# A change to a kernel

A Trainium2 kernel in Tile. Each change is traced through the code before it is run; then its result is given, and at the end why.

## The inputs

From the reference program:

~~~python
D_MODEL = 2048
BATCH = 1
SEQ = 256
DEPTH = 2
GRID_W = 64
CTX_LEN = 256
N_MLA_HEADS = 8
Q_RANK = 512
KV_RANK = 256
QK_NOPE = 128
QK_ROPE = 64
V_HEAD = 128
QK_HEAD = QK_NOPE + QK_ROPE
ATTN_SCALE = QK_HEAD ** -0.5
MLA_IN = Q_RANK + KV_RANK + QK_ROPE
MLA_OUT = N_MLA_HEADS * V_HEAD
Q_BLOCK = 128
ROPE_AXIS = QK_ROPE // 2
ROPE_FREQS = ROPE_AXIS // 2
ROPE_THETA = 10000.0
POOL_WIDTH = D_MODEL // 2
POOL_WINDOWS = (2, 4, 8, 16)
POOL_GROUPS = len(POOL_WINDOWS)
POOL_GROUP = POOL_WIDTH // POOL_GROUPS
IN_WIDTH = MLA_IN + POOL_WIDTH
EVEN_MIX_WIDTH = MLA_OUT + POOL_WIDTH
FOURIER_GROUPS = 4
FOURIER_GROUP = D_MODEL // FOURIER_GROUPS
D_FF = 4 * D_MODEL
EPS = 1e-6
N_EVEN = (DEPTH + 1) // 2
N_ODD = DEPTH // 2
kernel_name = 'hybrid_mla_pool_fourier_dit'
_drawn_inputs = setup_inputs
def setup_inputs(seed: int = 0) -> dict:
    key = jax.random.key(seed)
    ks = jax.random.split(key, 20)
    def nrm(k, shape, scale):
        return jax.random.normal(k, shape, jnp.float32) * scale
    return {
        'x': nrm(ks[0], (BATCH, SEQ, D_MODEL), 1.0),
        'c': nrm(ks[1], (BATCH, D_MODEL), 1.0),
        'ctx': nrm(ks[2], (BATCH, CTX_LEN, D_MODEL), 1.0),
        'c_ctx': nrm(ks[3], (D_MODEL,), 1.0),
        'w_mod': nrm(ks[4], (DEPTH, D_MODEL, 6 * D_MODEL), 0.5 * D_MODEL ** -0.5),
        'b_mod': nrm(ks[5], (DEPTH, 6 * D_MODEL), 0.02),
        'norm1': 1.0 + nrm(ks[6], (DEPTH, D_MODEL), 0.05),
        'norm2': 1.0 + nrm(ks[7], (DEPTH, D_MODEL), 0.05),
        'w_in': nrm(ks[8], (N_EVEN, D_MODEL, IN_WIDTH), D_MODEL ** -0.5),
        'q_norm': 1.0 + nrm(ks[9], (N_EVEN, Q_RANK), 0.05),
        'w_uq': nrm(ks[10], (N_EVEN, Q_RANK, N_MLA_HEADS * QK_HEAD), Q_RANK ** -0.5),
        'kv_norm': 1.0 + nrm(ks[11], (N_EVEN, KV_RANK), 0.05),
        'w_ukv': nrm(ks[12], (N_EVEN, KV_RANK, N_MLA_HEADS * (QK_NOPE + V_HEAD)), KV_RANK ** -0.5),
        'w_pool': nrm(ks[13], (N_EVEN, POOL_GROUPS, POOL_GROUP, POOL_GROUP), POOL_GROUP ** -0.5),
        'pool_scale': 1.0 + nrm(ks[14], (N_EVEN, POOL_WIDTH), 0.1),
        'w_out_even': nrm(ks[15], (N_EVEN, EVEN_MIX_WIDTH, D_MODEL), EVEN_MIX_WIDTH ** -0.5),
        'w_out_odd': nrm(ks[16], (N_ODD, D_MODEL, D_MODEL), D_MODEL ** -0.5),
        'w_mlp1': nrm(ks[17], (DEPTH, D_MODEL, D_FF), D_MODEL ** -0.5),
        'w_mlp2': nrm(ks[18], (DEPTH, D_FF, D_MODEL), D_FF ** -0.5),
        'final_norm': 1.0 + nrm(ks[19], (D_MODEL,), 0.05),
    }
def setup_inputs(seed=0):
    import zlib
    import numpy as np
    out = dict(_drawn_inputs(seed))
    spreads = {}
    factors = {'ctx': 5.174,
     'norm1': 3.855,
     'q_norm': 8.0,
     'w_uq': 2.997,
     'kv_norm': 8.0,
     'pool_scale': 2.755,
     'norm2': 4.68}
    for name, (base, spread) in spreads.items():
        noise = np.random.default_rng([zlib.crc32(name.encode()), seed]).standard_normal(out[name].shape)
        drawn = base * np.exp(spread * noise) if base else spread * noise
        out[name] = __import__('jax').numpy.asarray(drawn.astype(out[name].dtype))
    for name, factor in factors.items():
        out[name] = (out[name] * factor).astype(out[name].dtype)
    return out
~~~

## The kernel

This version passes the check below.

~~~python
import math
from contextlib import ExitStack
import numpy as np
import concourse.bass as bass
import concourse.tile as tile
from concourse import mybir
from concourse._compat import with_exitstack
F32 = mybir.dt.float32
F32R = mybir.dt.float32r
AF = mybir.ActivationFunctionType
ALU = mybir.AluOpType
AX = mybir.AxisListType
P = 128
T = 256
D = 2048
NB = D // P
DFF = 8192
NH = 8
NP = NH // 2
QR = 512
KVR = 256
EPS = 1e-6
SCALE = 192 ** -0.5
WINDOWS = (2, 4, 8, 16)
V_N1 = (0, 16)
V_N2 = (32, 48)
V_FN = 64
V_QN = 80
V_KN = 84
V_PS = 86
V_BM = (94, 190)
V_END = 286
@with_exitstack
def hybrid_dit(ctx: ExitStack, tc: tile.TileContext, xT, ctxT, c2, cb_in, vecs, wmod_s, wmod0, wmod1,
               w_q, w_kv, w_pl, w_uq, w_ukv, w_pool, w_oe, w_oo, w1, w2,
               rope, invc, ident_in, sel_in, dftc, dftn, out):
    nc = tc.nc
    cp = ctx.enter_context(tc.tile_pool(name="cp", bufs=1))
    wp = ctx.enter_context(tc.tile_pool(name="wp", bufs=3))
    mp = ctx.enter_context(tc.tile_pool(name="mp", bufs=2))
    hp = ctx.enter_context(tc.tile_pool(name="hp", bufs=3))
    ap = ctx.enter_context(tc.tile_pool(name="ap", bufs=42))
    sp = ctx.enter_context(tc.tile_pool(name="sp", bufs=10))
    tp = ctx.enter_context(tc.tile_pool(name="tp", bufs=4))
    pp = ctx.enter_context(tc.tile_pool(name="pp", bufs=6, space=bass.MemoryType.PSUM))
    pm = ctx.enter_context(tc.tile_pool(name="pm", bufs=2, space=bass.MemoryType.PSUM))
    def unit(name="u"):
        return ap.tile([P, 512], F32R, name=name, tag="a")
    def funit(name="fu"):
        return ap.tile([P, 512], F32, name=name, tag="a")
    def scr(name="s"):
        return sp.tile([P, T], F32, name=name, tag="s")
    def mmb(name="mm"):
        return pp.tile([P, 512], F32, name=name, tag="mm")
    def msb(name="ms"):
        return pm.tile([P, 512], F32, name=name, tag="ms")
    def tiny(n, name="t"):
        return tp.tile([P, 16], F32, name=name, tag=name)[:, :n]
    def mm(o, l, r, start, stop):
        nc.tensor.matmul(o, l, r, start=start, stop=stop, skip_group_check=True)
    def load(src, n=2048):
        w = wp.tile([P, 2048], F32, name="W", tag="W")
        nc.sync.dma_start(w[:, :n], src)
        return w
    def split(w, lo, n):
        h = hp.tile([P, 1024], F32R, name="H", tag="H")
        l = hp.tile([P, 1024], F32R, name="L", tag="L")
        nc.scalar.copy(h[:, :n], w[:, lo:lo + n])
        nc.vector.tensor_tensor(l[:, :n], w[:, lo:lo + n], h.bitcast(F32)[:, :n], ALU.subtract)
        return h, l
    def weights(src, nk, nn):
        w = load(src, nk * nn)
        per = max(1, 1024 // nn)
        got = []
        for k in range(0, nk, per):
            h, l = split(w, k * nn, min(per, nk - k) * nn)
            for i in range(min(per, nk - k)):
                got.append((h[:, i * nn:(i + 1) * nn], l[:, i * nn:(i + 1) * nn]))
        return got
    def split_act(u, src, n=T):
        nc.scalar.copy(u[:, :n], src)
        nc.vector.tensor_tensor(u[:, n:2 * n], src, u.bitcast(F32)[:, :n], ALU.subtract)
    def gather(ps):
        b = scr("b")
        nc.scalar.copy(b, ps[:, T:])
        s = scr("g")
        nc.vector.tensor_tensor(s, ps[:, :T], b, ALU.add)
        return s
    def mod_tile(src, col):
        w = mp.tile([P, 2048], F32, name="M", tag="M")
        nc.sync.dma_start(w, src)
        nc.vector.scalar_tensor_tensor(w, w, 1.0, cb, ALU.mult, ALU.mult, accum_out=col)
    c2s = cp.tile([P, 32], F32, name="c2s")
    nc.sync.dma_start(c2s, c2)
    vec = cp.tile([P, V_END], F32, name="vec")
    nc.sync.dma_start(vec, vecs)
    eps = cp.tile([P, 1], F32, name="eps")
    nc.gpsimd.memset(eps, EPS)
    ones = {}
    for n in (D, QR, KVR):
        ones[n] = cp.tile([P, P], F32, name=f"ones{n}")
        nc.gpsimd.memset(ones[n], 1.0 / n)
    ident = cp.tile([P, P], F32, name="ident")
    nc.sync.dma_start(ident, ident_in)
    sel = cp.tile([P, 2], F32, name="sel")
    nc.sync.dma_start(sel, sel_in)
    cb = cp.tile([P, D], F32, name="cb")
    ropet = cp.tile([P, 2, T], F32, name="ropet")
    invt = cp.tile([P, 4, T], F32, name="invt")
    x = cp.tile([P, NB, T], F32, name="x")
    mods = [cp.tile([P, 6, NB], F32, name=f"mods{l}") for l in range(2)]
    cmod = cp.tile([P, 2, NB], F32, name="cmod")
    def column(i):
        return vec[:, i:i + 1]
    csil = cp.tile([P, 2, NB], F32, name="csil")
    nc.scalar.activation(csil.rearrange("p a b -> p (a b)"), c2s, AF.Silu)
    cstf = funit("cstf").rearrange("p (k s) -> p k s", s=32)
    nc.gpsimd.memset(cstf, 0.0)
    nc.vector.tensor_copy(cstf[:, :, 0], csil[:, 0])
    nc.vector.tensor_copy(cstf[:, :, 1], csil[:, 1])
    cst = [ap.tile([P, 4, P], F32R, name=f"cst{i}", tag="a") for i in range(4)]
    for i in range(4):
        nc.gpsimd.memset(cst[i].bitcast(F32), 0.0)
        for s in range(2):
            nc.scalar.copy(cst[i][:, :, s], csil[:, s, 4 * i:4 * i + 4])
            nc.vector.tensor_tensor(cst[i][:, :, 2 + s], csil[:, s, 4 * i:4 * i + 4],
                                    cst[i].bitcast(F32)[:, :, s], ALU.subtract)
    def start_mod(ng, which):
        row = mmb("mrow")
        for kt in range(4):
            w = load(wmod_s[which * 4 + ng, kt])
            for lo, n in ((0, 1024), (1024, 512)):
                h, l = split(w, lo, n)
                for i in range(n // 512):
                    kb = lo // 512 + i
                    mm(row, cst[kt][:, kb, :], h[:, i * 512:(i + 1) * 512], kt == 0 and kb == 0, False)
                    mm(row, cst[kt][:, kb, :], l[:, i * 512:(i + 1) * 512], False, False)
            mm(row[:32], cstf[:, 4 * kt + 3, :], w[:, 1536:], False, kt == 3)
        rs = funit("rows")
        nc.scalar.copy(rs, row)
        tr = msb("mtr")
        for j in range(4):
            mm(tr[:, 2 * j:2 * j + 2], rs[:, j * P:(j + 1) * P], sel, True, True)
        bias = vec[:, V_BM[0] + which * NB + 4 * ng:V_BM[0] + which * NB + 4 * ng + 4]
        trv = tr[:, :8].rearrange("p (j s) -> p j s", s=2)
        nc.vector.tensor_tensor(mods[0][:, which, 4 * ng:4 * ng + 4], trv[:, :, 0], bias, ALU.add)
        nc.vector.tensor_tensor(cmod[:, which, 4 * ng:4 * ng + 4], trv[:, :, 1], bias, ALU.add)
    def sumsq(acc, src, first):
        if first:
            nc.scalar.square(acc, src)
        else:
            q = scr("q")
            nc.scalar.square(q, src)
            nc.vector.tensor_tensor(acc, acc, q, ALU.add)
    def rstd(acc, n, w=T):
        ps = msb("var")
        mm(ps[:, :w], ones[n], acc, True, True)
        s = funit("sd")[:, :w]
        r = funit("rs")[:, :w]
        a = funit("nw")[:, :w]
        nc.scalar.activation(s, ps[:, :w], AF.Sqrt, bias=eps)
        nc.vector.reciprocal(r, s)
        nc.vector.tensor_tensor(a, r, r, ALU.mult)
        nc.vector.scalar_tensor_tensor(a, ps[:, :w], EPS, a, ALU.add, ALU.mult)
        nc.vector.tensor_scalar(a, a, -0.5, 1.5, ALU.mult, ALU.add)
        nc.vector.tensor_tensor(r, r, a, ALU.mult)
        return r
    def modulated(src, r, scol, bcol):
        u = unit("h")
        t = scr("xr")
        nc.vector.tensor_tensor(t, src, r, ALU.mult)
        h = scr("hf")
        nc.scalar.activation(u[:, :T], t, AF.Identity, bias=bcol, scale=scol)
        nc.vector.tensor_scalar(h, t, scol, bcol, ALU.mult, ALU.add)
        nc.vector.tensor_tensor(u[:, T:], h, u.bitcast(F32)[:, :T], ALU.subtract)
        return u
    def scales(m, which, norm, lo=0, n=NB):
        v = m[:, which, lo:lo + n]
        nc.vector.scalar_tensor_tensor(v, v, 1.0, vec[:, norm + lo:norm + lo + n], ALU.add, ALU.mult)
    qa = [mmb(f"qa{i}") for i in range(2)]
    ka = [mmb(f"ka{i}") for i in range(3)]
    hx, hc = [], []
    rx = rc = None
    cx = []
    for ng in range(4):
        start_mod(ng, 1)
        if ng == 0:
            for i in range(4):
                nc.sync.dma_start(x[:, 4 * i:4 * i + 4], xT[:, 4 * i:4 * i + 4])
            for i in range(8):
                cx.append(funit("cx").rearrange("p (a b) -> p a b", b=T))
                nc.sync.dma_start(cx[i], ctxT[:, 2 * i:2 * i + 2])
            accx, accc = scr("acx"), scr("acc")
            for i in range(NB):
                sumsq(accx, x[:, i], i == 0)
            for i in range(NB):
                sumsq(accc, cx[i // 2][:, i % 2], i == 0)
            rx = cp.tile([P, T], F32, name="rx")
            rc = cp.tile([P, T], F32, name="rc")
            nc.vector.tensor_copy(rx, rstd(accx, D))
            nc.vector.tensor_copy(rc, rstd(accc, D))
        start_mod(ng, 0)
        scales(mods[0], 1, V_N1[0], 4 * ng, 4)
        scales(cmod, 1, V_N1[0], 4 * ng, 4)
        wkv = weights(w_kv[ng], 4, 384)
        wq = weights(w_q[ng], 4, 512)
        for i in range(4 * ng, 4 * ng + 4):
            hc.append(modulated(cx[i // 2][:, i % 2], rc, cmod[:, 1, i:i + 1], cmod[:, 0, i:i + 1]))
            hx.append(modulated(x[:, i], rx, mods[0][:, 1, i:i + 1], mods[0][:, 0, i:i + 1]))
        for kb in range(4):
            k = 4 * ng + kb
            h, l = wkv[kb]
            for j in range(3):
                js = slice(j * P, (j + 1) * P)
                for s, u in enumerate((hc[k], hx[k])):
                    o = ka[j][:, s * T:(s + 1) * T]
                    mm(o, h[:, js], u[:, :T], k == 0 and s == 0, False)
                    mm(o, h[:, js], u[:, T:], False, False)
                    mm(o, l[:, js], u[:, :T], False, k == NB - 1 and s == 1)
            h, l = wq[kb]
            for j in range(4):
                js = slice(j * P, (j + 1) * P)
                o = qa[j // 2][:, (j % 2) * T:(j % 2 + 1) * T]
                mm(o, h[:, js], hx[k][:, :T], k == 0 and j % 2 == 0, False)
                mm(o, h[:, js], hx[k][:, T:], False, False)
                mm(o, l[:, js], hx[k][:, :T], False, k == NB - 1 and j % 2 == 1)
    nc.sync.dma_start(ropet, rope)
    nc.sync.dma_start(invt, invc)
    nc.sync.dma_start(cb, cb_in)
    nc.scalar.activation(cb, cb, AF.Silu)
    acck = funit("acck")
    q = funit("kq")
    nc.scalar.square(acck, ka[0])
    nc.scalar.square(q, ka[1])
    nc.vector.tensor_tensor(acck, acck, q, ALU.add)
    rk = rstd(acck, KVR, 512)
    kvh, kvl = [], []
    for j in range(2):
        f = funit("kvf")
        nc.vector.scalar_tensor_tensor(f, ka[j], column(V_KN + j), rk, ALU.mult, ALU.mult)
        kvh.append(unit("kvh"))
        kvl.append(unit("kvl"))
        nc.scalar.copy(kvh[j], f)
        nc.vector.tensor_tensor(kvl[j], f, kvh[j].bitcast(F32), ALU.subtract)
    accq = scr("accq")
    for j in range(4):
        sumsq(accq, qa[j // 2][:, (j % 2) * T:(j % 2 + 1) * T], j == 0)
    rq = rstd(accq, QR)
    ql = []
    for j in range(4):
        f = scr("qf")
        nc.vector.scalar_tensor_tensor(f, qa[j // 2][:, (j % 2) * T:(j % 2 + 1) * T], column(V_QN + j), rq,
                                       ALU.mult, ALU.mult)
        ql.append(unit("ql"))
        split_act(ql[j], f)
    def rotary(s):
        r = scr("rot")
        nc.vector.stream_shuffle(r, s, list(range(16, 32)) + list(range(16)))
        nc.vector.tensor_tensor(s, s, ropet[:, 0], ALU.mult)
        nc.vector.tensor_tensor(r, r, ropet[:, 1], ALU.mult)
        nc.vector.tensor_tensor(s, s, r, ALU.add)
    krh, krl = unit("krh"), unit("krl")
    kr = scr("kr")
    nc.scalar.copy(kr, ka[2][:, T:])
    rotary(kr)
    nc.scalar.copy(krh[:, :T], ka[2][:, :T])
    nc.vector.tensor_tensor(krl[:, :T], ka[2][:, :T], krh.bitcast(F32)[:, :T], ALU.subtract)
    nc.scalar.copy(krh[:, T:], kr)
    nc.vector.tensor_tensor(krl[:, T:], kr, krh.bitcast(F32)[:, T:], ALU.subtract)
    def product(ps, wts, j, acts, first, last):
        js = slice(j * P, (j + 1) * P)
        n = len(wts)
        for k in range(n):
            h, l = wts[k]
            mm(ps, h[:, js], acts[k], first and k == 0, False)
            mm(ps[:, T:], l[:, js], acts[k][:, :T], False, last and k == n - 1)
    def narrow(o, wts, j, acts, first, last):
        js = slice(j * P, (j + 1) * P)
        n = len(wts)
        for k in range(n):
            h, l = wts[k]
            mm(o, h[:, js], acts[k][:, :T], first and k == 0, False)
            mm(o, h[:, js], acts[k][:, T:], False, False)
            mm(o, l[:, js], acts[k][:, :T], False, last and k == n - 1)
    def linear(src, kts, acts, evac, half=False, extra=None):
        if half:
            bank = [mmb() for _ in range(2)]
            ps = [bank[j // 2][:, (j % 2) * T:(j % 2 + 1) * T] for j in range(4)]
        else:
            ps = [mmb() for _ in range(4)]
        for i, kt in enumerate(kts):
            wts = weights(src(kt), 4, 512)
            if extra:
                extra()
            for k in (0, 2):
                first, last = i == 0 and k == 0, i == len(kts) - 1 and k == 2
                for j in range(4):
                    part = acts[4 * kt + k:4 * kt + k + 2]
                    if half:
                        narrow(ps[j], wts[k:k + 2], j, part, first and j % 2 == 0, last and j % 2 == 1)
                    else:
                        product(ps[j], wts[k:k + 2], j, part, first, last)
                    if last:
                        evac(j, ps[j])
    attn = []
    def project(pr):
        wuq = weights(w_uq[pr], 4, 384)
        wkv = weights(w_ukv[pr], 2, 512)
        qn, kn, vt = [], [], []
        ps = mmb("qn")
        pr_ = mmb("qr")
        narrow(pr_[:, :T], wuq, 2, ql, True, True)
        for j in range(2):
            o = ps[:, j * T:(j + 1) * T]
            narrow(o, wuq, j, ql, j == 0, j == 1)
            qn.append(unit("qn"))
        for j in range(2):
            split_act(qn[j], ps[:, j * T:(j + 1) * T])
        s = scr("qrs")
        nc.scalar.copy(s, pr_[:, :T])
        rotary(s)
        qr = unit("qr")
        split_act(qr, s)
        for j in range(2):
            js = slice(j * P, (j + 1) * P)
            ps = mmb("kn")
            for k in range(2):
                h, l = wkv[k]
                mm(ps, h[:, js], kvh[k], k == 0, False)
                mm(ps, h[:, js], kvl[k], False, False)
                mm(ps, l[:, js], kvh[k], False, k == 1)
            kh, kl = unit("knh"), unit("knl")
            nc.scalar.copy(kh, ps)
            nc.vector.tensor_tensor(kl, ps, kh.bitcast(F32), ALU.subtract)
            kn.append((kh, kl))
        for tb in range(2):
            ps = mmb("v")
            for half in range(2):
                ts = slice((2 * tb + half) * P, (2 * tb + half + 1) * P)
                o = ps[:, half * T:(half + 1) * T]
                for k in range(2):
                    h, l = wkv[k]
                    mm(o, kvh[k][:, ts], h[:, T:], k == 0 and half == 0, False)
                    mm(o, kvl[k][:, ts], h[:, T:], False, False)
                    mm(o, kvh[k][:, ts], l[:, T:], False, k == 1 and half == 1)
            vh, vl = unit("vh"), unit("vl")
            nc.scalar.copy(vh, ps)
            nc.vector.tensor_tensor(vl, ps, vh.bitcast(F32), ALU.subtract)
            vt.append((vh, vl))
        return qn, qr, kn, vt
    def attend(pr, proj):
        qn, qr, kn, vt = proj
        for j in range(2):
            rows = slice(j * 64, (j + 1) * 64)
            kh, kl = kn[j]
            pt = []
            for qb in range(2):
                qh, qlo = slice(qb * P, (qb + 1) * P), slice(T + qb * P, T + (qb + 1) * P)
                ps = mmb("sc")
                mm(ps, qn[j][:, qh], kh, True, False)
                mm(ps, qn[j][:, qh], kl, False, False)
                mm(ps, qn[j][:, qlo], kh, False, False)
                mm(ps, qr[rows, qh], krh[rows], False, False)
                mm(ps, qr[rows, qh], krl[rows], False, False)
                mm(ps, qr[rows, qlo], krh[rows], False, True)
                mx, sm, rs = tiny(1, "mx"), tiny(1, "sm"), tiny(1, "rc")
                nc.vector.reduce_max(mx, ps, axis=AX.X)
                nc.vector.tensor_scalar(mx, mx, -SCALE, None, ALU.mult)
                p = funit("p")
                nc.scalar.activation(p, ps, AF.Exp, bias=mx, scale=SCALE, accum_out=sm)
                nc.vector.reciprocal(rs, sm)
                nc.vector.tensor_scalar(p, p, rs, None, ALU.mult)
                pt.append(p)
            po = mmb("pv")
            for kk in range(2):
                tr = msb("tr")
                for half in range(2):
                    for qb in range(2):
                        kb = 2 * kk + half
                        nc.tensor.transpose(tr[:, half * T + qb * P:half * T + (qb + 1) * P],
                                            pt[qb][:, kb * P:(kb + 1) * P], ident)
                for half in range(2):
                    u = unit("pu")
                    split_act(u, tr[:, half * T:(half + 1) * T])
                    vh, vl = vt[kk]
                    vs = slice(half * T + j * P, half * T + (j + 1) * P)
                    mm(po[:, :T], vh[:, vs], u[:, :T], kk == 0 and half == 0, False)
                    mm(po[:, :T], vh[:, vs], u[:, T:], False, False)
                    mm(po[:, :T], vl[:, vs], u[:, :T], False, kk == 1 and half == 1)
            o = unit("at")
            split_act(o, po[:, :T])
            attn.append(o)
    pooled = []
    def pool_in(half):
        us = []
        def evac(j, ps):
            pad = funit("pad")
            nc.gpsimd.memset(pad[:, :16], 0.0)
            nc.gpsimd.memset(pad[:, 16 + T:32 + T], 0.0)
            nc.scalar.copy(pad[:, 16:16 + T], ps)
            us.append(pad)
        linear(lambda kt: w_pl[half, kt], range(4), hx, evac, half=True)
        for j, pad in enumerate(us):
            g = 2 * half + j // 2
            w = WINDOWS[g]
            cur, lo, hi, d = pad, 0, 32 + T, 1
            while d < w:
                nxt = funit("win")
                a, b = (1, 0) if d == 1 else (d // 2, d // 2)
                lo, hi = lo + a, hi - b
                nc.vector.tensor_tensor(nxt[:, lo:hi], cur[:, lo - a:hi - a], cur[:, lo + b:hi + b], ALU.add)
                cur = nxt
                d *= 2
            m = scr("mean")
            nc.vector.tensor_tensor(m, cur[:, 16:16 + T], invt[:, g], ALU.mult)
            nc.vector.tensor_tensor(m, m, pad[:, 16:16 + T], ALU.subtract)
            u = unit("pl")
            split_act(u, m)
            pooled.append(u)
    mixed = []
    def pool_out():
        wts = weights(w_pool, 8, 256)
        for g in range(4):
            ps = mmb("po")
            for j in range(2):
                narrow(ps[:, j * T:(j + 1) * T], wts[2 * g:2 * g + 2], j, pooled[2 * g:2 * g + 2], j == 0, j == 1)
            for j in range(2):
                s = scr("ps")
                nc.scalar.mul(s, ps[:, j * T:(j + 1) * T], column(V_PS + 2 * g + j))
                u = unit("mx")
                split_act(u, s)
                mixed.append(u)
    class Mods:
        def __init__(self):
            self.todo = []
        def add(self, l, which, norm=None):
            src = wmod0[which - 2] if l == 0 else wmod1[which]
            for j in range(NB):
                self.todo.append((l, which, norm, j, src[j]))
        def step(self, n=1):
            for _ in range(n):
                if not self.todo:
                    return
                l, which, norm, j, src = self.todo.pop(0)
                mod_tile(src, mods[l][:, which, j:j + 1])
                if j == NB - 1:
                    v = mods[l][:, which]
                    b = V_BM[l] + which * NB
                    nc.vector.tensor_tensor(v, v, vec[:, b:b + NB], ALU.add)
                    if norm is not None:
                        scales(mods[l], which, norm)
    mq = Mods()
    mq.add(0, 2)
    mq.add(0, 4, V_N2[0])
    mq.add(0, 3)
    pj = project(0)
    pool_in(0)
    attend(0, pj)
    pj = project(1)
    pool_in(1)
    attend(1, pj)
    pj = project(2)
    pool_out()
    mq.step(4)
    attend(2, pj)
    pj = project(3)
    mq.step(4)
    attend(3, pj)
    mq.step(8)
    def residual(l, which, stats, half=False):
        def at(ng):
            def evac(j, ps):
                i = 4 * ng + j
                g = mods[l][:, which, i:i + 1]
                if not half:
                    t = scr("rt")
                    nc.scalar.mul(t, ps[:, T:], g)
                nc.vector.scalar_tensor_tensor(x[:, i], ps[:, :T], g, x[:, i], ALU.mult, ALU.add)
                if not half:
                    nc.vector.tensor_tensor(x[:, i], x[:, i], t, ALU.add)
                if stats is not None:
                    sumsq(stats, x[:, i], i == 0)
            return evac
        return at
    def renorm(acc, l, wsc, wsh):
        r = rstd(acc, D)
        return [modulated(x[:, i], r, mods[l][:, wsc, i:i + 1], mods[l][:, wsh, i:i + 1]) for i in range(NB)]
    def stat(name):
        return cp.tile([P, T], F32, name=name)
    acc = stat("acc0")
    ev = residual(0, 2, acc, True)
    feats = attn + mixed
    for ng in range(4):
        linear(lambda kt: w_oe[ng, kt], (2, 3, 0, 1), feats, ev(ng), half=True, extra=lambda: mq.step(2))
    mq.step(99)
    h = renorm(acc, 0, 4, 3)
    def mlp(l, h, acc, every):
        gate = residual(l, 5, acc)
        part = residual(l, 5, None)
        count = [0]
        def extra():
            count[0] += 1
            if count[0] <= NB or count[0] % every == 0:
                mq.step(1)
        for ch in range(4):
            hid = []
            def evac(j, ps):
                s = gather(ps)
                r, f = scr("rl"), scr("hd")
                nc.scalar.activation(r, s, AF.Relu)
                nc.vector.scalar_tensor_tensor(f, s, 0.0, r, ALU.max, ALU.mult)
                u = unit("hid")
                nc.scalar.square(u[:, :T], r)
                nc.vector.tensor_tensor(u[:, T:], f, u.bitcast(F32)[:, :T], ALU.subtract)
                hid.append(u)
            for ng in range(4):
                linear(lambda kt: w1[l, 4 * ch + ng, kt], range(4), h, evac, extra=extra)
            for ng in range(4):
                linear(lambda kt: w2[l, ch, ng, kt], range(4), hid, (gate if ch == 3 else part)(ng), extra=extra)
    mq.add(0, 5)
    mq.add(1, 1, V_N1[1])
    mq.add(1, 0)
    mq.add(1, 2)
    acc = stat("acc1")
    mlp(0, h, acc, 2)
    mq.step(99)
    mq.add(1, 4, V_N2[1])
    mq.add(1, 3)
    wc = load(dftc)
    cw = []
    for i in range(4):
        ch_, cl_ = unit("ch"), unit("cl")
        nc.scalar.copy(ch_, wc[:, i * 512:(i + 1) * 512])
        nc.vector.tensor_tensor(cl_, wc[:, i * 512:(i + 1) * 512], ch_.bitcast(F32), ALU.subtract)
        cw.append((ch_, cl_))
    wn = load(dftn, 1024)
    pos = []
    for i in range(4):
        u = unit("pos")
        split_act(u, wn[:, i * T:(i + 1) * T])
        pos.append(u)
    h = renorm(acc, 1, 1, 0)
    freq = []
    for g in range(4):
        st = []
        for th in range(2):
            hs, ls = slice(th * P, (th + 1) * P), slice(T + th * P, T + (th + 1) * P)
            ps = mmb("f1")
            for k in range(4):
                u = h[4 * g + k]
                wh, wl = cw[k]
                mm(ps, u[:, hs], wh, k == 0, False)
                mm(ps, u[:, hs], wl, False, False)
                mm(ps, u[:, ls], wh, False, k == 3)
            ah = hp.tile([P, 640], F32R, name="ah", tag="H")
            al = hp.tile([P, 640], F32R, name="al", tag="L")
            nc.scalar.copy(ah[:, :512], ps)
            nc.scalar.copy(ah[:, 513:640], ps[:, 1:P])
            nc.scalar.copy(ah[:, 512:513], ps[:, 256:257])
            nc.vector.tensor_tensor(al[:, :512], ps, ah.bitcast(F32)[:, :512], ALU.subtract)
            nc.vector.tensor_copy(al[:, 513:640], al.bitcast(F32)[:, 1:P])
            nc.vector.tensor_copy(al[:, 512:513], al.bitcast(F32)[:, 256:257])
            nc.vector.memset(ah.bitcast(F32)[:, 256:257], 0.0)
            nc.vector.memset(al.bitcast(F32)[:, 256:257], 0.0)
            st.append((ah, al))
        def stage2(o, lo, which, first):
            for th in range(2):
                ah, al = st[th]
                u = pos[2 * which + th]
                ls = slice(lo, lo + P)
                mm(o, ah[:, ls], u[:, :T], first and th == 0, False)
                mm(o, ah[:, ls], u[:, T:], False, False)
                mm(o, al[:, ls], u[:, :T], False, th == 1)
        p0, p1, pmx = mmb("p0"), mmb("p1"), mmb("pmx")
        stage2(p0[:, :T], 0, 0, True)
        stage2(p0[:, T:], 256, 1, False)
        stage2(pmx[:, :T], 512, 0, True)
        stage2(p1[:, :T], 128, 0, True)
        stage2(p1[:, T:], 384, 1, False)
        q0, q1 = scr("q0"), scr("q1")
        nc.scalar.copy(q0, p0[:, T:])
        nc.scalar.copy(q1, p1[:, T:])
        for a, b, op in ((p0, q0, ALU.subtract), (p1, q1, ALU.subtract), (pmx, q0, ALU.add), (p1, q1, ALU.add)):
            f = scr("ff")
            nc.vector.tensor_tensor(f, a[:, :T], b, op)
            u = unit("fr")
            split_act(u, f)
            freq.append(u)
    acc = stat("acc2")
    ev = residual(1, 2, acc)
    for ng in range(4):
        linear(lambda kt: w_oo[ng, kt], range(4), freq, ev(ng), extra=lambda: mq.step(2))
    mq.step(99)
    h = renorm(acc, 1, 4, 3)
    mq.add(1, 5)
    acc = stat("acc3")
    mlp(1, h, acc, 1)
    r = rstd(acc, D)
    for i in range(NB):
        o = scr("o")
        nc.vector.scalar_tensor_tensor(o, x[:, i], column(V_FN + i), r, ALU.mult, ALU.mult)
        nc.sync.dma_start(out[:, i], o)
def _cols(v):
    return v.reshape(-1, P).T
def _pack(w, nn=512, nk=4):
    k, n = w.shape
    t = w.reshape(k // (P * nk), nk, P, n // nn, nn).transpose(3, 0, 2, 1, 4)
    return np.ascontiguousarray(t).reshape(n // nn, k // (P * nk), P, nk * nn)
def _tables():
    n = np.arange(T)
    inv = 10000.0 ** (-2.0 * np.arange(16) / 32)
    inv = inv.astype(np.float32)
    ang = np.concatenate([np.tile((n // 64)[:, None].astype(np.float32) * inv, (1, 2)),
                          np.tile((n % 64)[:, None].astype(np.float32) * inv, (1, 2))], 1)
    sign = np.tile(np.repeat([-1.0, 1.0], 16), 2)
    rope = np.stack([np.tile(np.cos(ang).T, (2, 1)), np.tile((np.sin(ang) * sign).T, (2, 1))], 1)
    cnt = []
    for w in WINDOWS:
        lo, hi = np.clip(n - w // 2, 0, T), np.clip(n + w // 2, 0, T)
        cnt.append(1.0 / (hi - lo))
    invc = np.broadcast_to(np.stack(cnt)[None], (P, 4, T))
    c = np.arange(512)[:, None].astype(np.float64)
    k = np.arange(512)[None]
    dft = np.where(k <= 256, np.cos(2 * np.pi * ((c * k) % 512) / 512),
                   np.sin(2 * np.pi * ((c * (k - 256)) % 512) / 512))
    dftc = dft.reshape(4, P, 512).transpose(1, 0, 2).reshape(P, 2048)
    a = 2 * np.pi * (np.outer(n, n) % T) / T
    s = 1.0 / math.sqrt(T * 512)
    dftn = np.stack([np.cos(a) * s, np.sin(a) * s]).reshape(2, 2, P, T).transpose(2, 0, 1, 3).reshape(P, 1024)
    sel = np.zeros((P, 2))
    sel[:4] = [[1, 0], [0, 1], [1, 0], [0, 1]]
    return [np.ascontiguousarray(t, dtype=np.float32) for t in (rope, invc, np.eye(P), sel, dftc, dftn)]
def _layout(x, c, ctx, c_ctx, w_mod, b_mod, norm1, norm2, w_in, q_norm, w_uq, kv_norm, w_ukv,
            w_pool, pool_scale, w_out_even, w_out_odd, w_mlp1, w_mlp2, final_norm):
    a = {}
    a["xT"] = x[0].T.reshape(NB, P, T).transpose(1, 0, 2)
    a["ctxT"] = ctx[0].T.reshape(NB, P, T).transpose(1, 0, 2)
    a["c2"] = np.concatenate([_cols(c[0]), _cols(c_ctx)], 1)
    a["cb"] = np.broadcast_to(c, (P, D))
    a["vecs"] = np.concatenate([_cols(v) for v in (
        norm1[0], norm1[1], norm2[0], norm2[1], final_norm, q_norm[0], kv_norm[0], pool_scale[0],
        b_mod[0], b_mod[1])], 1)
    a["wmod_s"] = _pack(w_mod[0][:, :2 * D])
    a["wmod0"] = w_mod[0][:, 2 * D:].T.reshape(4, NB, P, D)
    a["wmod1"] = w_mod[1].T.reshape(6, NB, P, D)
    wi = w_in[0]
    a["w_q"] = _pack(wi[:, :512])[0]
    a["w_kv"] = _pack(np.concatenate([wi[:, 512:832], wi[:, 768:832]], 1), 384)[0]
    a["w_pl"] = _pack(wi[:, 832:])
    uq = w_uq[0].reshape(QR, NP, 2, 192)
    uq = np.concatenate([uq[..., :128].reshape(QR, NP, 256), uq[..., 128:].reshape(QR, NP, 128)], 2)
    a["w_uq"] = _pack(uq.reshape(QR, NP * 384), 384)[:, 0]
    ukv = w_ukv[0].reshape(KVR, NP, 2, 2, 128).transpose(0, 1, 3, 2, 4).reshape(KVR, NP * 512)
    a["w_ukv"] = _pack(ukv, 512, 2)[:, 0]
    a["w_pool"] = w_pool[0].reshape(8, P, 256).transpose(1, 0, 2).reshape(P, 2048)
    a["w_oe"] = _pack(w_out_even[0])
    f = np.arange(P)
    perm = np.concatenate([g * 512 + np.concatenate([f, P + f, np.where(f == 0, 256, 512 - f), 384 - f])
                           for g in range(4)])
    a["w_oo"] = _pack(w_out_odd[0][perm])
    a["w1"] = np.stack([_pack(w_mlp1[l]) for l in range(2)])
    a["w2"] = np.stack([np.stack([_pack(w_mlp2[l][i * D:(i + 1) * D]) for i in range(4)]) for l in range(2)])
    for name, t in zip(("rope", "invc", "ident", "sel", "dftc", "dftn"), _tables()):
        a[name] = t
    return {n: np.ascontiguousarray(t) for n, t in a.items()}
def kernel(**inputs):
    import concourse.bacc as _bacc
    from concourse.bass_utils import run_bass_kernel_spmd as _run
    arrays = _layout(**{n: np.asarray(t) for n, t in inputs.items()})
    nc = _bacc.Bacc("TRN2", target_bir_lowering=False, num_devices=1)
    args = [nc.dram_tensor(f"in_{n}", t.shape, mybir.dt.from_np(t.dtype), kind="ExternalInput").ap()
            for n, t in arrays.items()]
    args.append(nc.dram_tensor("out_t", (P, NB, T), F32, kind="ExternalOutput").ap())
    with tile.TileContext(nc) as tc:
        hybrid_dit(tc, *args)
    r = _run(nc, [{f"in_{n}": t for n, t in arrays.items()}], core_ids=[0])
    got = r.results[0]["out_t"].reshape(P, NB, T)
    return np.ascontiguousarray(got.transpose(1, 0, 2).reshape(D, T).T).reshape(1, T, D)
~~~

## The check

Each version is built for the chip and then run in the instruction-level simulator with its race detector on. The run must end, and the outputs must be finite and agree with the reference within bounds. A version can fail by a data race, a semaphore race, a deadlock, NaN or inf, wrong values, a read of memory that it has not written, or a refusal by the build. The simulator fills memory that was never written with NaN and refuses most reads of bytes that still belong to an earlier tile. Tile gives a tile its slot at its first write; tiles of one tag take their slots in the order in which the code first writes them, while other ready work may be reordered; a deadlock over slots is found when the kernel is built.

## Change 1, to the kernel above

~~~diff
--- before.py
+++ after.py
@@ -35,12 +35,14 @@
                w_q, w_kv, w_pl, w_uq, w_ukv, w_pool, w_oe, w_oo, w1, w2,
                rope, invc, ident_in, sel_in, dftc, dftn, out):
     nc = tc.nc
+    ctx.enter_context(tc.manual_schedule(engines={mybir.EngineType.SP}))
     cp = ctx.enter_context(tc.tile_pool(name="cp", bufs=1))
-    wp = ctx.enter_context(tc.tile_pool(name="wp", bufs=3))
+    wp = ctx.enter_context(tc.tile_pool(name="wp", bufs=4))
     mp = ctx.enter_context(tc.tile_pool(name="mp", bufs=2))
-    hp = ctx.enter_context(tc.tile_pool(name="hp", bufs=3))
-    ap = ctx.enter_context(tc.tile_pool(name="ap", bufs=42))
-    sp = ctx.enter_context(tc.tile_pool(name="sp", bufs=10))
+    hp = ctx.enter_context(tc.tile_pool(name="hp", bufs=4))
+    ap = ctx.enter_context(tc.tile_pool(name="ap", bufs=44))
+    sp = ctx.enter_context(tc.tile_pool(name="sp", bufs=8))
+    sq = ctx.enter_context(tc.tile_pool(name="sq", bufs=2))
     tp = ctx.enter_context(tc.tile_pool(name="tp", bufs=4))
     pp = ctx.enter_context(tc.tile_pool(name="pp", bufs=6, space=bass.MemoryType.PSUM))
     pm = ctx.enter_context(tc.tile_pool(name="pm", bufs=2, space=bass.MemoryType.PSUM))
@@ -94,19 +96,17 @@
     nc.sync.dma_start(c2s, c2)
     vec = cp.tile([P, V_END], F32, name="vec")
     nc.sync.dma_start(vec, vecs)
-    eps = cp.tile([P, 1], F32, name="eps")
-    nc.gpsimd.memset(eps, EPS)
+    one = cp.tile([P, P], F32, name="one")
+    nc.gpsimd.memset(one, 1.0)
     ones = {}
     for n in (D, QR, KVR):
-        ones[n] = cp.tile([P, P], F32, name=f"ones{n}")
+        ones[n] = cp.tile([P, 1], F32, name=f"ones{n}")
         nc.gpsimd.memset(ones[n], 1.0 / n)
     ident = cp.tile([P, P], F32, name="ident")
     nc.sync.dma_start(ident, ident_in)
     sel = cp.tile([P, 2], F32, name="sel")
     nc.sync.dma_start(sel, sel_in)
     cb = cp.tile([P, D], F32, name="cb")
-    ropet = cp.tile([P, 2, T], F32, name="ropet")
-    invt = cp.tile([P, 4, T], F32, name="invt")
     x = cp.tile([P, NB, T], F32, name="x")
     mods = [cp.tile([P, 6, NB], F32, name=f"mods{l}") for l in range(2)]
     cmod = cp.tile([P, 2, NB], F32, name="cmod")
@@ -114,6 +114,8 @@
         return vec[:, i:i + 1]
     csil = cp.tile([P, 2, NB], F32, name="csil")
     nc.scalar.activation(csil.rearrange("p a b -> p (a b)"), c2s, AF.Silu)
+    nc.sync.dma_start(cb, cb_in)
+    nc.scalar.activation(cb, cb, AF.Silu)
     cstf = funit("cstf").rearrange("p (k s) -> p k s", s=32)
     nc.gpsimd.memset(cstf, 0.0)
     nc.vector.tensor_copy(cstf[:, :, 0], csil[:, 0])
@@ -129,13 +131,15 @@
         row = mmb("mrow")
         for kt in range(4):
             w = load(wmod_s[which * 4 + ng, kt])
-            for lo, n in ((0, 1024), (1024, 512)):
+            wide = kt % 2
+            for lo, n in ((0, 1024), (1024, 512 if wide else 1024)):
                 h, l = split(w, lo, n)
                 for i in range(n // 512):
                     kb = lo // 512 + i
                     mm(row, cst[kt][:, kb, :], h[:, i * 512:(i + 1) * 512], kt == 0 and kb == 0, False)
                     mm(row, cst[kt][:, kb, :], l[:, i * 512:(i + 1) * 512], False, False)
-            mm(row[:32], cstf[:, 4 * kt + 3, :], w[:, 1536:], False, kt == 3)
+            if wide:
+                mm(row[:32], cstf[:, 4 * kt + 3, :], w[:, 1536:], False, kt == 3)
         rs = funit("rows")
         nc.scalar.copy(rs, row)
         tr = msb("mtr")
@@ -153,26 +157,30 @@
             nc.scalar.square(q, src)
             nc.vector.tensor_tensor(acc, acc, q, ALU.add)
     def rstd(acc, n, w=T):
+        nb = w // P
         ps = msb("var")
-        mm(ps[:, :w], ones[n], acc, True, True)
-        s = funit("sd")[:, :w]
-        r = funit("rs")[:, :w]
-        a = funit("nw")[:, :w]
-        nc.scalar.activation(s, ps[:, :w], AF.Sqrt, bias=eps)
+        for b in range(nb):
+            mm(ps[:, b:b + 1], acc[:, b * P:(b + 1) * P], ones[n][:, :1], True, True)
+        v, s, r, a = tiny(4, "va")[:, :nb], tiny(4, "sd")[:, :nb], tiny(4, "rr")[:, :nb], tiny(4, "nw")[:, :nb]
+        nc.vector.tensor_scalar(v, ps[:, :nb], EPS, None, ALU.add)
+        nc.scalar.activation(s, v, AF.Sqrt)
         nc.vector.reciprocal(r, s)
         nc.vector.tensor_tensor(a, r, r, ALU.mult)
-        nc.vector.scalar_tensor_tensor(a, ps[:, :w], EPS, a, ALU.add, ALU.mult)
+        nc.vector.tensor_tensor(a, a, v, ALU.mult)
         nc.vector.tensor_scalar(a, a, -0.5, 1.5, ALU.mult, ALU.add)
         nc.vector.tensor_tensor(r, r, a, ALU.mult)
-        return r
+        out = msb("rb")
+        for b in range(nb):
+            d = scr("dg")[:, :P]
+            nc.vector.tensor_scalar(d, ident, r[:, b:b + 1], None, ALU.mult)
+            mm(out[:, b * P:(b + 1) * P], one, d, True, True)
+        return out[:, :w]
     def modulated(src, r, scol, bcol):
         u = unit("h")
         t = scr("xr")
-        nc.vector.tensor_tensor(t, src, r, ALU.mult)
-        h = scr("hf")
-        nc.scalar.activation(u[:, :T], t, AF.Identity, bias=bcol, scale=scol)
-        nc.vector.tensor_scalar(h, t, scol, bcol, ALU.mult, ALU.add)
-        nc.vector.tensor_tensor(u[:, T:], h, u.bitcast(F32)[:, :T], ALU.subtract)
+        nc.vector.scalar_tensor_tensor(t, src, scol, r, ALU.mult, ALU.mult)
+        nc.scalar.activation(u[:, :T], t, AF.Identity, bias=bcol)
+        nc.vector.scalar_tensor_tensor(u[:, T:], t, bcol, u.bitcast(F32)[:, :T], ALU.add, ALU.subtract)
         return u
     def scales(m, which, norm, lo=0, n=NB):
         v = m[:, which, lo:lo + n]
@@ -180,60 +188,72 @@
     qa = [mmb(f"qa{i}") for i in range(2)]
     ka = [mmb(f"ka{i}") for i in range(3)]
     hx, hc = [], []
-    rx = rc = None
     cx = []
-    for ng in range(4):
-        start_mod(ng, 1)
-        if ng == 0:
-            for i in range(4):
-                nc.sync.dma_start(x[:, 4 * i:4 * i + 4], xT[:, 4 * i:4 * i + 4])
-            for i in range(8):
-                cx.append(funit("cx").rearrange("p (a b) -> p a b", b=T))
-                nc.sync.dma_start(cx[i], ctxT[:, 2 * i:2 * i + 2])
-            accx, accc = scr("acx"), scr("acc")
-            for i in range(NB):
-                sumsq(accx, x[:, i], i == 0)
-            for i in range(NB):
-                sumsq(accc, cx[i // 2][:, i % 2], i == 0)
-            rx = cp.tile([P, T], F32, name="rx")
-            rc = cp.tile([P, T], F32, name="rc")
-            nc.vector.tensor_copy(rx, rstd(accx, D))
-            nc.vector.tensor_copy(rc, rstd(accc, D))
-        start_mod(ng, 0)
+    def stream_norms():
+        for i in range(4):
+            nc.sync.dma_start(x[:, 4 * i:4 * i + 4], xT[:, 4 * i:4 * i + 4])
+        for i in range(8):
+            cx.append(funit("cx").rearrange("p (a b) -> p a b", b=T))
+            nc.sync.dma_start(cx[i], ctxT[:, 2 * i:2 * i + 2])
+        accx, accc = scr("acx"), scr("acc")
+        for i in range(NB):
+            sumsq(accx, x[:, i], i == 0)
+        for i in range(NB):
+            sumsq(accc, cx[i // 2][:, i % 2], i == 0)
+        r = funit("rxc")
+        nc.scalar.copy(r[:, :T], rstd(accx, D))
+        nc.scalar.copy(r[:, T:], rstd(accc, D))
+        return r[:, :T], r[:, T:]
+    def latents(ng):
         scales(mods[0], 1, V_N1[0], 4 * ng, 4)
         scales(cmod, 1, V_N1[0], 4 * ng, 4)
-        wkv = weights(w_kv[ng], 4, 384)
-        wq = weights(w_q[ng], 4, 512)
-        for i in range(4 * ng, 4 * ng + 4):
-            hc.append(modulated(cx[i // 2][:, i % 2], rc, cmod[:, 1, i:i + 1], cmod[:, 0, i:i + 1]))
-            hx.append(modulated(x[:, i], rx, mods[0][:, 1, i:i + 1], mods[0][:, 0, i:i + 1]))
-        for kb in range(4):
-            k = 4 * ng + kb
-            h, l = wkv[kb]
-            for j in range(3):
-                js = slice(j * P, (j + 1) * P)
-                for s, u in enumerate((hc[k], hx[k])):
-                    o = ka[j][:, s * T:(s + 1) * T]
-                    mm(o, h[:, js], u[:, :T], k == 0 and s == 0, False)
-                    mm(o, h[:, js], u[:, T:], False, False)
-                    mm(o, l[:, js], u[:, :T], False, k == NB - 1 and s == 1)
-            h, l = wq[kb]
-            for j in range(4):
-                js = slice(j * P, (j + 1) * P)
-                o = qa[j // 2][:, (j % 2) * T:(j % 2 + 1) * T]
-                mm(o, h[:, js], hx[k][:, :T], k == 0 and j % 2 == 0, False)
-                mm(o, h[:, js], hx[k][:, T:], False, False)
-                mm(o, l[:, js], hx[k][:, :T], False, k == NB - 1 and j % 2 == 1)
+        wkv = load(w_kv[ng], 1536)
+        wq = load(w_q[ng])
+        for half in range(2):
+            for k in (4 * ng + 2 * half, 4 * ng + 2 * half + 1):
+                hc.append(modulated(cx[k // 2][:, k % 2], rc, cmod[:, 1, k:k + 1], cmod[:, 0, k:k + 1]))
+                hx.append(modulated(x[:, k], rx, mods[0][:, 1, k:k + 1], mods[0][:, 0, k:k + 1]))
+            h, l = split(wkv, 768 * half, 768)
+            for i in range(2):
+                k = 4 * ng + 2 * half + i
+                for j in range(3):
+                    js = slice(i * 384 + j * P, i * 384 + (j + 1) * P)
+                    for s, u in enumerate((hc[k], hx[k])):
+                        o = ka[j][:, s * T:(s + 1) * T]
+                        mm(o, h[:, js], u[:, :T], k == 0 and s == 0, False)
+                        mm(o, h[:, js], u[:, T:], False, False)
+                        mm(o, l[:, js], u[:, :T], False, k == NB - 1 and s == 1)
+            h, l = split(wq, 1024 * half, 1024)
+            for i in range(2):
+                k = 4 * ng + 2 * half + i
+                for j in range(4):
+                    js = slice(i * 512 + j * P, i * 512 + (j + 1) * P)
+                    o = qa[j // 2][:, (j % 2) * T:(j % 2 + 1) * T]
+                    mm(o, h[:, js], hx[k][:, :T], k == 0 and j % 2 == 0, False)
+                    mm(o, h[:, js], hx[k][:, T:], False, False)
+                    mm(o, l[:, js], hx[k][:, :T], False, k == NB - 1 and j % 2 == 1)
+    start_mod(0, 1)
+    rx, rc = stream_norms()
+    start_mod(0, 0)
+    for ng in range(4):
+        if ng < 3:
+            start_mod(ng + 1, 1)
+        latents(ng)
+        if ng < 3:
+            start_mod(ng + 1, 0)
+    ropet = funit("ropet").rearrange("p (a b) -> p a b", b=T)
     nc.sync.dma_start(ropet, rope)
-    nc.sync.dma_start(invt, invc)
-    nc.sync.dma_start(cb, cb_in)
-    nc.scalar.activation(cb, cb, AF.Silu)
+    invt = []
+    for i in range(2):
+        invt += [t for t in [funit("invt")]]
+        nc.sync.dma_start(invt[i].rearrange("p (a b) -> p a b", b=T), invc[:, 2 * i:2 * i + 2])
     acck = funit("acck")
     q = funit("kq")
     nc.scalar.square(acck, ka[0])
     nc.scalar.square(q, ka[1])
     nc.vector.tensor_tensor(acck, acck, q, ALU.add)
-    rk = rstd(acck, KVR, 512)
+    rk = funit("rk")
+    nc.scalar.copy(rk, rstd(acck, KVR, 512))
     kvh, kvl = [], []
     for j in range(2):
         f = funit("kvf")
@@ -245,7 +265,8 @@
     accq = scr("accq")
     for j in range(4):
         sumsq(accq, qa[j // 2][:, (j % 2) * T:(j % 2 + 1) * T], j == 0)
-    rq = rstd(accq, QR)
+    rq = scr("rq")
+    nc.scalar.copy(rq, rstd(accq, QR))
     ql = []
     for j in range(4):
         f = scr("qf")
@@ -256,8 +277,8 @@
     def rotary(s):
         r = scr("rot")
         nc.vector.stream_shuffle(r, s, list(range(16, 32)) + list(range(16)))
-        nc.vector.tensor_tensor(s, s, ropet[:, 0], ALU.mult)
-        nc.vector.tensor_tensor(r, r, ropet[:, 1], ALU.mult)
+        nc.vector.tensor_tensor(s, s, ropet[:, 0, :], ALU.mult)
+        nc.vector.tensor_tensor(r, r, ropet[:, 1, :], ALU.mult)
         nc.vector.tensor_tensor(s, s, r, ALU.add)
     krh, krl = unit("krh"), unit("krl")
     kr = scr("kr")
@@ -369,7 +390,7 @@
                 p = funit("p")
                 nc.scalar.activation(p, ps, AF.Exp, bias=mx, scale=SCALE, accum_out=sm)
                 nc.vector.reciprocal(rs, sm)
-                nc.vector.tensor_scalar(p, p, rs, None, ALU.mult)
+                nc.scalar.mul(p, p, rs)
                 pt.append(p)
             po = mmb("pv")
             for kk in range(2):
@@ -392,19 +413,14 @@
             attn.append(o)
     pooled = []
     def pool_in(half):
-        us = []
         def evac(j, ps):
             pad = funit("pad")
             nc.gpsimd.memset(pad[:, :16], 0.0)
             nc.gpsimd.memset(pad[:, 16 + T:32 + T], 0.0)
             nc.scalar.copy(pad[:, 16:16 + T], ps)
-            us.append(pad)
-        linear(lambda kt: w_pl[half, kt], range(4), hx, evac, half=True)
-        for j, pad in enumerate(us):
             g = 2 * half + j // 2
-            w = WINDOWS[g]
             cur, lo, hi, d = pad, 0, 32 + T, 1
-            while d < w:
+            while d < WINDOWS[g]:
                 nxt = funit("win")
                 a, b = (1, 0) if d == 1 else (d // 2, d // 2)
                 lo, hi = lo + a, hi - b
@@ -412,11 +428,12 @@
                 cur = nxt
                 d *= 2
             m = scr("mean")
-            nc.vector.tensor_tensor(m, cur[:, 16:16 + T], invt[:, g], ALU.mult)
+            nc.vector.tensor_tensor(m, cur[:, 16:16 + T], invt[g // 2][:, (g % 2) * T:(g % 2 + 1) * T], ALU.mult)
             nc.vector.tensor_tensor(m, m, pad[:, 16:16 + T], ALU.subtract)
             u = unit("pl")
             split_act(u, m)
             pooled.append(u)
+        linear(lambda kt: w_pl[half, kt], range(4), hx, evac, half=True, extra=lambda: mq.step(R))
     mixed = []
     def pool_out():
         wts = weights(w_pool, 8, 256)
@@ -425,22 +442,23 @@
             for j in range(2):
                 narrow(ps[:, j * T:(j + 1) * T], wts[2 * g:2 * g + 2], j, pooled[2 * g:2 * g + 2], j == 0, j == 1)
             for j in range(2):
-                s = scr("ps")
-                nc.scalar.mul(s, ps[:, j * T:(j + 1) * T], column(V_PS + 2 * g + j))
                 u = unit("mx")
-                split_act(u, s)
+                sc, o = column(V_PS + 2 * g + j), ps[:, j * T:(j + 1) * T]
+                nc.scalar.mul(u[:, :T], o, sc)
+                nc.vector.scalar_tensor_tensor(u[:, T:], o, sc, u.bitcast(F32)[:, :T], ALU.mult, ALU.subtract)
                 mixed.append(u)
     class Mods:
         def __init__(self):
             self.todo = []
+            self.due = 0.0
         def add(self, l, which, norm=None):
             src = wmod0[which - 2] if l == 0 else wmod1[which]
             for j in range(NB):
                 self.todo.append((l, which, norm, j, src[j]))
-        def step(self, n=1):
-            for _ in range(n):
-                if not self.todo:
-                    return
+        def step(self, n=1.0):
+            self.due += n
+            while self.due >= 1 and self.todo:
+                self.due -= 1
                 l, which, norm, j, src = self.todo.pop(0)
                 mod_tile(src, mods[l][:, which, j:j + 1])
                 if j == NB - 1:
@@ -453,20 +471,7 @@
     mq.add(0, 2)
     mq.add(0, 4, V_N2[0])
     mq.add(0, 3)
-    pj = project(0)
-    pool_in(0)
-    attend(0, pj)
-    pj = project(1)
-    pool_in(1)
-    attend(1, pj)
-    pj = project(2)
-    pool_out()
-    mq.step(4)
-    attend(2, pj)
-    pj = project(3)
-    mq.step(4)
-    attend(3, pj)
-    mq.step(8)
+    R = 1.45
     def residual(l, which, stats, half=False):
         def at(ng):
             def evac(j, ps):
@@ -486,12 +491,27 @@
         r = rstd(acc, D)
         return [modulated(x[:, i], r, mods[l][:, wsc, i:i + 1], mods[l][:, wsh, i:i + 1]) for i in range(NB)]
     def stat(name):
-        return cp.tile([P, T], F32, name=name)
+        return sq.tile([P, T], F32, name=name, tag="st")
+    def out_pool(ng):
+        linear(lambda kt: w_oe[ng, kt], (2, 3), [None] * 8 + mixed, residual(0, 2, None, True)(ng), half=True,
+               extra=lambda: mq.step(R))
+    pool_in(0)
+    pool_in(1)
+    pj = project(0)
+    mq.step(2 * R)
+    pool_out()
+    mq.step(R)
+    out_pool(0)
+    for pr in range(NP):
+        attend(pr, pj)
+        if pr < NP - 1:
+            pj = project(pr + 1)
+            mq.step(2 * R)
+            out_pool(pr + 1)
     acc = stat("acc0")
-    ev = residual(0, 2, acc, True)
-    feats = attn + mixed
     for ng in range(4):
-        linear(lambda kt: w_oe[ng, kt], (2, 3, 0, 1), feats, ev(ng), half=True, extra=lambda: mq.step(2))
+        linear(lambda kt: w_oe[ng, kt], (0, 1), attn, residual(0, 2, acc, True)(ng), half=True,
+               extra=lambda: mq.step(R))
     mq.step(99)
     h = renorm(acc, 0, 4, 3)
     def mlp(l, h, acc, every):
@@ -500,17 +520,16 @@
         count = [0]
         def extra():
             count[0] += 1
-            if count[0] <= NB or count[0] % every == 0:
-                mq.step(1)
+            mq.step(1 if count[0] <= NB else every)
         for ch in range(4):
             hid = []
             def evac(j, ps):
                 s = gather(ps)
                 r, f = scr("rl"), scr("hd")
                 nc.scalar.activation(r, s, AF.Relu)
-                nc.vector.scalar_tensor_tensor(f, s, 0.0, r, ALU.max, ALU.mult)
+                nc.scalar.square(f, r)
                 u = unit("hid")
-                nc.scalar.square(u[:, :T], r)
+                nc.scalar.copy(u[:, :T], f)
                 nc.vector.tensor_tensor(u[:, T:], f, u.bitcast(F32)[:, :T], ALU.subtract)
                 hid.append(u)
             for ng in range(4):
@@ -521,11 +540,10 @@
     mq.add(1, 1, V_N1[1])
     mq.add(1, 0)
     mq.add(1, 2)
-    acc = stat("acc1")
-    mlp(0, h, acc, 2)
-    mq.step(99)
     mq.add(1, 4, V_N2[1])
     mq.add(1, 3)
+    acc = stat("acc1")
+    mlp(0, h, acc, 0.6)
     wc = load(dftc)
     cw = []
     for i in range(4):
@@ -589,7 +607,7 @@
     acc = stat("acc2")
     ev = residual(1, 2, acc)
     for ng in range(4):
-        linear(lambda kt: w_oo[ng, kt], range(4), freq, ev(ng), extra=lambda: mq.step(2))
+        linear(lambda kt: w_oo[ng, kt], range(4), freq, ev(ng), extra=lambda: mq.step(1))
     mq.step(99)
     h = renorm(acc, 1, 4, 3)
     mq.add(1, 5)
~~~

### Trace

1. The hunks, in order.
- Pools: SP order made manual; wp 3→4, hp 3→4, ap 42→44, sp 10→8, new `sq` (2).
- Constants: `eps` dropped, `one` added, `ones[n]` becomes [P,1]; `ropet`, `invt` leave `cp`; `cb` loaded early.
- `start_mod`: even `kt` splits all 2048 columns.
- `rstd`: statistics per token, then a diagonal matmul into PSUM tag "ms".
- `modulated`: one fused multiply; tile "hf" gone.
- Latents: reordered into `stream_norms` and `latents`.
- `ropet`, `invt` in tag "a"; `rk`, `rq` copied to SBUF.
- Softmax scale moves to ScalarE; `pool_in` works inside `evac`; `pool_out` loses "ps".
- `Mods.step` becomes fractional with `due`.
- Output projection split into `out_pool` and an attention half; `stat` moves to `sq`; MLP square path and step rates altered.

2. Does SBUF still hold it? In bytes per partition, rounded to 32. `cp`: c2s 128, vec 1152, one 512, ones 96, ident 512, sel 32, cb 8192, x 16384, mods 768, cmod 128, csil 128 = 28032. wp 32768, mp 16384, hp 2×4×4096 = 32768, ap 44×2048 = 90112, sp 8192, sq 2048. tp has seven tags (mx, sm, rc, va, sd, rr, nw) ×4×64 = 1792. Sum 212096. The Trainium skill's SBUF page gives about 208 KiB usable after descriptor scratch, 212992. It fits by 896 bytes; small reserved constants are not printed, so some risk stays.

3. `rstd`. `mm(ps[:, b:b + 1], acc[:, b * P:(b + 1) * P], ones[n][:, :1], True, True)`: the stationary is [128 channels, 128 tokens], the moving [128,1], so partition m receives token m's mean. For w=256 nb is 2, for 512 it is 4. Does the second `start` spoil the first column? The PSUM page says such a matmul clears the bits of the bank, not data, and each column is a single complete matmul, so column 0 survives. Then v = mean + EPS, s = sqrt, r = 1/s, a = r²v, 1.5 − 0.5a, r·a: the same Newton step. `d` is ident times `r[:, b:b+1]`, and `one.T @ d` puts r[n] in every row. `out` is local to `rstd`, so the kernel's output argument is not hidden from the last loop. The result is right.

4. Two "ms" slots: `ps` and `out`. In `stream_norms` the first `out` is copied to `r[:, :T]` before the second `rstd`; its `ps` takes a slot whose readers are earlier. In `renorm` and at the end `r` stays in PSUM, and no `msb` lies among its readers. Every user, `scalar_tensor_tensor(t, src, scol, r, ...)` and the final one, has at most one PSUM input (x or cx is SBUF). The `kvf` and `qf` lines read `ka`, `qa` from PSUM, but `rk` and `rq` are SBUF copies by then. That closes the two-PSUM-inputs question.

5. `modulated`: t = src·scale·r; u_hi = rounded(t + b); u_lo = (t + b) − u_hi. Algebraically unchanged. In `pool_out`, hi = o·sc rounded and lo = o·sc − hi, with `o` the only PSUM input. MLP: f = relu², hi = copy of f, lo = f − hi. All agree.

6. `start_mod`: kt=0 and 2 use blocks kb 0..3, kt=1 and 3 use kb 0..2 plus the fp32 `row[:32]` product on columns 1536..2047. Stop is at kt=3, which is wide, and start at kt=0, kb=0. All 16 blocks are covered.

7. `latents`: `wkv` half 1 starts at 768 = 2×384, `js` ends at 768; `wq` half starts at 1024. k runs 0..3, ..., 12..15, with start at k=0 and the last stop at k=15. Columns for ng need start_mod(ng,1) and (ng,0): (0,·) come before the loop, (ng+1,1) before `latents(ng)`, (ng+1,0) after it, so for ng=3 both were issued in trip 2. PSUM "mm": three ka and two qa held, plus one `row` = 6 of 6; `row` is read before the next is needed.

8. Does tag "a" overrun 44? Latents: cstf and cst 5, cx 8, rxc 1, hx 16, a few hc: about 34. `pool_in(1)`: hx 16, ropet 1, invt 2, kvh/kvl 4, ql 4, krh/krl 2 = 29; pooled up to 8 = 37; pad and two windows reach 40. `pool_out`: ropet, kv, ql, kr 11 + projection 11 + pooled 8 + mixed up to 8 = 38. `project(3)`: 11 + mixed 8 + attn 6 + 11 = 36. MLP: h 16 + hid 16 = 32. Fourier: cw 8 + pos 4 + h 16 = 28, and freq adds 4 per group as four h go. All below 44.

9. Other slots. sp with 8: the MLP evac holds b, g, rl, hd; `stream_norms` holds accx, accc, q, then dg. hp: `project` holds two H for `wuq`, one for `wkv`, of 4. `sq`: acc0..acc3 are live one after another. Can SP's fixed order close a cycle, a W load stuck behind an M load? The M slot is freed by the vector product of two tiles earlier, which needs only its own load and `cb`, loaded long before. Since tiles of a tag are taken in code order and code-order liveness fits, the earliest unfinished instruction can always go. No cycle. How `manual_schedule` works is not printed.

10. Are mods ready in time? `out_pool(0)` reads `mods[0][:, 2]`. Steps before it: 8×1.45 = 11.6, +2.9, +1.45 = 15.95, only 15 tiles. Suspicion: column 15 and the bias missing. But `extra` runs before the products, so its first call brings 17.4 and the sixteenth tile with the bias is traced before any `evac`. Closed, by one call. Which 4 and 3 finish at `step(99)`.

11. `due` keeps its surplus: 47.85 + 99 − 48 = 98.85. The first `extra` of mlp(0) then pops all 96 queued tiles at once. This is a burst through two M slots, only slow; (1,1), (1,0), (1,2) are done well before use although `step(99)` after mlp(0) is gone. (1,5) pops in mlp(1)'s first call. No stale column.

12. Projection halves: kts (2,3) index acts 8..15, which `[None] * 8 + mixed` fills; (0,1) index attn 0..7. Each starts its own bank group, and x receives both through tracked writes; statistics are taken only on the second. `invt[g // 2][:, (g % 2) * T:...]` matches its two loads. `R` and `mq` are bound before the first `pool_in` call. `eps` has no reader left.

13. Weighing: no certain fault is found. The riskiest access is `mods[0][:, 2]` in `out_pool(0)`, closed by `extra()` standing ahead of the product loop. The remaining doubt is the 896-byte space margin and the scheduling call. The forecast is a pass.

Verdict before the run: it passes the check (chance of passing: 83 in 100).

### Result

The version passed the check.

## Why change 1 passed

A near version deadlocked:

~~~text
DeadlockException: Deadlock detected!
Tile vl_2217 (needed by I-2219, InstTensorTensor from kernel.py::369) is waiting for a slot of tag 'a' of pool 'ap' (bufs=42); all of that tag's slots are held by h_1239, h_1249, h_1327, h_1337, h_1501, h_1511, h_1589, h_1599, h_555, h_565, h_643, h_653, h_897, h_907, h_985, h_995, invt_1676, knh_2171, knh_2182, knl_2172, knl_2183, krh_1780, krl_1781, kvh_1716, kvh_1722, kvl_1717, kvl_1723, pl_2063, pl_2071, pl_2081, pl_2091, ql_1762, ql_1767, ql_1772, ql_1777, qn_2136, qn_2149, qr_2161, ropet_1672, vh_2199, vh_2216, vl_2200.
[cut]
~~~

From that version to this one (the hunks that bear on the fault; 3 others are left out):

~~~diff
--- before.py
+++ after.py
@@ -41,5 +41,5 @@
     mp = ctx.enter_context(tc.tile_pool(name="mp", bufs=2))
     hp = ctx.enter_context(tc.tile_pool(name="hp", bufs=4))
-    ap = ctx.enter_context(tc.tile_pool(name="ap", bufs=42))
+    ap = ctx.enter_context(tc.tile_pool(name="ap", bufs=44))
     sp = ctx.enter_context(tc.tile_pool(name="sp", bufs=8))
     sq = ctx.enter_context(tc.tile_pool(name="sq", bufs=2))
@@ -477,20 +473,4 @@
     mq.add(0, 3)
     R = 1.45
-    pool_in(0)
-    pj = project(0)
-    mq.step(2 * R)
-    pj2 = project(1)
-    mq.step(2 * R)
-    attend(0, pj)
-    pool_in(1)
-    attend(1, pj2)
-    pj = project(2)
-    mq.step(2 * R)
-    attend(2, pj)
-    pool_out()
-    mq.step(R)
-    pj = project(3)
-    mq.step(2 * R)
-    attend(3, pj)
     def residual(l, which, stats, half=False):
         def at(ng):
@@ -513,9 +493,24 @@
     def stat(name):
         return sq.tile([P, T], F32, name=name, tag="st")
+    def out_pool(ng):
+        linear(lambda kt: w_oe[ng, kt], (2, 3), [None] * 8 + mixed, residual(0, 2, None, True)(ng), half=True,
+               extra=lambda: mq.step(R))
+    pool_in(0)
+    pool_in(1)
+    pj = project(0)
+    mq.step(2 * R)
+    pool_out()
+    mq.step(R)
+    out_pool(0)
+    for pr in range(NP):
+        attend(pr, pj)
+        if pr < NP - 1:
+            pj = project(pr + 1)
+            mq.step(2 * R)
+            out_pool(pr + 1)
     acc = stat("acc0")
-    ev = residual(0, 2, acc, True)
-    feats = attn + mixed
     for ng in range(4):
-        linear(lambda kt: w_oe[ng, kt], (2, 3, 0, 1), feats, ev(ng), half=True, extra=lambda: mq.step(R))
+        linear(lambda kt: w_oe[ng, kt], (0, 1), attn, residual(0, 2, acc, True)(ng), half=True,
+               extra=lambda: mq.step(R))
     mq.step(99)
     h = renorm(acc, 0, 4, 3)
~~~

The resource at fault in the near version is tag `a`, 44 slots in this version. The rule comes from the message: when all of its tag's slots are held, a tile's first write waits until some holder of its tag is released.

The near version ran `pool_in(0)` and then `project(0)`, while `pool_in(1)` still lay ahead. The message lists 42 holders: sixteen `h`, four `pl`, four `ql`, four `kvh`/`kvl`, two `krh`/`krl`, `ropet`, one `invt`, and ten of the eleven `project(0)` tiles. `vl_2217` is the eleventh, so 43 were needed. The sixteen `h` tiles are read again only by the later `pool_in(1)`, so none could go.

Two slots more would let `project(0)` finish, but the old order then wrote `project(1)`, eleven further tiles with `attend(0, pj)` still to come: 54 by count (not run).

What keeps this version right is the order `pool_in(0)`, `pool_in(1)`, `pj = project(0)`. By then every `hx` and `invt` tile has had its last reader. Eleven lasting tiles, eight `pooled` and eleven projected make 30. One projection is live at a time, since each `attend(pr, pj)` precedes `project(pr + 1)`. The fullest code-order point found is `pool_in(0)`: 29 + 3 pooled + `pad` and two windows = 35.

On a chip. No chip run of this version is shown, and a pass in the simulator leaves that open.

The trace in hindsight. Step 8 decided it: it counts tag `a` and every sum stays below 44. Some of its sums are too high.

- Step 8, "pad and two windows reach 40": during `evac` in `pool_in(1)` only `hx[14]` and `hx[15]` and the second `invt` still have readers, so the count is about 24.
- Step 8, "pooled 8 + mixed up to 8 = 38": each group's two pooled tiles go before its two mixed tiles come, so it stays at 30.
- Step 8, "= 36": `project(3)` is the last reader of `ql`, `ropet`, `kvh` and `kvl`, and all of those reads stand before its last `vl` is written, so 27 are held there.
- Step 8, "about 34" in the latents: each `cx` goes as its two `hx` come, and `cstf` and `cst` go after `start_mod(3, 0)`, before the last four `hx`, so the code-order count stays at about 22.
- Step 10, "Which 4 and 3 finish at `step(99)`": 33 × 1.45 = 47.85, so 47 of 48 tiles are already out; only the last of which 3 remains.

The pass settles steps 2 and 9, which rested on unprinted reservations and `manual_schedule`.

To carry over. When a change reorders phases that share one slot tag, add up the tiles whose last reader still lies ahead at each phase, in code order, and compare with `bufs`; raising `bufs` by two does not replace finishing the last reader of sixteen tiles first.
